# A change to a kernel

A Trainium2 kernel in raw Bass. Each change is traced through the code before it is run; then its result is given, and at the end why.

## The inputs

From the reference program:

~~~python
D_MODEL = 1024
BATCH = 1
SEQ = 256
DEPTH = 1
CHUNK = 64
N_META = 16
Q_BLOCK = 128
ROPE_THETA = 10000.0
NORM_EPS = 1e-6
NEG_INF = -1e30
FOX_HEADS = 8
FOX_HEAD_DIM = 64
DSA_HEADS = 8
Q_RANK = 256
KV_RANK = 128
QK_NOPE_DIM = 64
QK_ROPE_DIM = 32
V_HEAD_DIM = 64
IDX_HEADS = 4
IDX_HEAD_DIM = 64
IDX_ROPE_DIM = 32
IDX_TOPK_MAX = 256
N_EXPERTS = 32
TOP_K = 4
D_EXPERT = D_MODEL
SWIGLU_ALPHA = 1.702
SWIGLU_LIMIT = 7.0
EXPERT_BLOCK = 128
FOX_WIDTH = FOX_HEADS * FOX_HEAD_DIM
DSA_WIDTH = DSA_HEADS * V_HEAD_DIM
IN_SPLITS = (FOX_WIDTH, FOX_WIDTH, FOX_WIDTH, FOX_HEADS, Q_RANK, KV_RANK, QK_ROPE_DIM, IDX_HEAD_DIM, IDX_HEADS, D_MODEL, D_MODEL)
D_IN = sum(IN_SPLITS)
kernel_name = 'hybrid_fox_dsa_moe_meta_layer'
_drawn_inputs = setup_inputs
def setup_inputs(seed: int = 0) -> dict:
    key = jax.random.key(seed)
    ks = jax.random.split(key, 24)
    f32 = jnp.float32
    L = DEPTH
    def nrm(k, shape, scale):
        return jax.random.normal(k, shape, f32) * scale
    def gain(k, shape):
        return 1.0 + 0.02 * jax.random.normal(k, shape, f32)
    return {
        'x': nrm(ks[0], (BATCH, SEQ, D_MODEL), 1.0),
        'meta_tokens': nrm(ks[1], (N_META, D_MODEL), 1.0),
        'norm_mix_g': gain(ks[2], (L, D_MODEL)),
        'w_in': nrm(ks[3], (L, D_MODEL, D_IN), D_MODEL ** -0.5),
        'b_forget': nrm(ks[4], (L, FOX_HEADS), 0.1),
        'q_norm_g': gain(ks[5], (L, Q_RANK)),
        'w_uq': nrm(ks[6], (L, Q_RANK, DSA_HEADS * (QK_NOPE_DIM + QK_ROPE_DIM)), Q_RANK ** -0.5),
        'kv_norm_g': gain(ks[7], (L, KV_RANK)),
        'w_uk': nrm(ks[8], (L, DSA_HEADS, QK_NOPE_DIM, KV_RANK), KV_RANK ** -0.5),
        'w_uv': nrm(ks[9], (L, DSA_HEADS, KV_RANK, V_HEAD_DIM), KV_RANK ** -0.5),
        'w_qidx': nrm(ks[10], (L, Q_RANK, IDX_HEADS * IDX_HEAD_DIM), Q_RANK ** -0.5),
        'kidx_ln_g': gain(ks[11], (L, IDX_HEAD_DIM)),
        'kidx_ln_b': nrm(ks[12], (L, IDX_HEAD_DIM), 0.02),
        'w_branch_a': nrm(ks[13], (L, FOX_WIDTH, D_MODEL), FOX_WIDTH ** -0.5),
        'w_branch_b': nrm(ks[14], (L, DSA_WIDTH, D_MODEL), DSA_WIDTH ** -0.5),
        'w_out': nrm(ks[15], (L, D_MODEL, D_MODEL), D_MODEL ** -0.5),
        'norm_ffn_g': gain(ks[16], (L, D_MODEL)),
        'w_router': nrm(ks[17], (L, D_MODEL, N_EXPERTS), D_MODEL ** -0.5),
        'b_router': nrm(ks[18], (L, N_EXPERTS), 0.01),
        'w_gate_up': nrm(ks[19], (L, N_EXPERTS, D_MODEL, 2 * D_EXPERT), D_MODEL ** -0.5),
        'b_gate_up': nrm(ks[20], (L, N_EXPERTS, 2 * D_EXPERT), 0.01),
        'w_down': nrm(ks[21], (L, N_EXPERTS, D_EXPERT, D_MODEL), D_EXPERT ** -0.5),
        'b_down': nrm(ks[22], (L, N_EXPERTS, D_MODEL), 0.01),
        'norm_final_g': gain(ks[23], (D_MODEL,)),
    }
def setup_inputs(seed=0):
    import zlib
    import numpy as np
    out = dict(_drawn_inputs(seed))
    spreads = {}
    factors = {'kv_norm_g': 3.241, 'b_gate_up': 8.0, 'b_down': 8.0, 'norm_final_g': 2.904}
    for name, (base, spread) in spreads.items():
        noise = np.random.default_rng([zlib.crc32(name.encode()), seed]).standard_normal(out[name].shape)
        drawn = base * np.exp(spread * noise) if base else spread * noise
        out[name] = jnp.asarray(drawn.astype(out[name].dtype))
    for name, factor in factors.items():
        out[name] = (out[name] * factor).astype(out[name].dtype)
    return out
~~~

## The kernel

This version passes the check below. Parts that the changes do not touch are left out, as marked.

~~~python
import concourse.bass as bass
from concourse import mybir
from contextlib import ExitStack
P = 128
D = 1024
SEQ = 256
META = 16
KEYS = META + SEQ
CH = D // P
HEADS = 8
HD = 64
NOPE, ROPE = 64, 32
QK = NOPE + ROPE
QRANK, KVRANK = 256, 128
IH, ID = 4, 64
TOPK_SEL = 64
EXPERTS, TOPK = 32, 4
ARENA = 32352
CAP = 64
PAIRS = EXPERTS // 2
RCOLS = EXPERTS + 2
EPS = 1e-6
# ... lines 23 to 26 left out
MID = 8 + QRANK + KVRANK + ROPE + ID + IH
# ... lines 28 to 31 left out
TILES = [(P, META), (P, META + P), (META, 0)]
WIDTH = [META + P, META + 2 * P]
K_ID, K_LT, K_ONE, K_FM, K_CM, K_IOTA, K_COS, K_SIN = 0, 128, 256, 384, 656, 928, 992, 1040
K_THR = 1088
KCOLS = 1092
# ... lines 37 to 39 left out
GU_ROWS = 4
DN_ROWS = 2 * GU_ROWS
EWIDTH = GU_ROWS * 2 * D
ESLOT = 2 * NSLOT * SLOT // EWIDTH
GU_LOADS = CH // GU_ROWS
EXPERT_LOADS = GU_LOADS + 1
# ... lines 46 to 48 left out
QWIDTH = EWIDTH // QUARTERS
UNROLL = 2
TURN_LOADS = 2 * UNROLL * EXPERT_LOADS
TURN_USES = TURN_LOADS // ESLOT
# ... lines 53 to 59 stand in the diff
KEPT_EXPERT = 2 * UNROLL * KEPT_TURN + 1
# ... lines 61 to 65 left out
BIAS_TURN = KEPT_TURN + 1
# ... lines 67 to 69 left out
V_MIX, V_FFN, V_Q, V_KV, V_ROWS = 0, 8, 16, 18, 19
# ... lines 71 to 105 left out
def build(nc, x, meta, w_in, b_forget, w_uq, w_uk, w_uv, w_qidx, kln_g, kln_b, w_a, w_b, w_out,
# ... lines 107 to 114 left out
    with ctx:
        def sb(name, cols, dt=f32):
            return ctx.enter_context(nc.sbuf_tensor(name, [P, cols], dt))
        def sem(name):
            return ctx.enter_context(nc.semaphore(name))
        ring = sb("ring", NSLOT * SLOT)
        kst = sb("kst", KCOLS)
        h1 = sb("h1", 2 * D)
        vT = sb("vT", V_ROWS)
# ... lines 124 to 127 left out
        st = sb("st", 64)
# ... lines 129 to 136 left out
        def take(n):
            at[0] += n
            assert at[0] <= ARENA, at[0]
            return arena[:, at[0] - n:at[0]]
# ... lines 141 to 197 left out
        prm = [late[:, 512 + n * P:512 + (n + 1) * P] for n in range(2)]
# ... lines 199 to 205 stand in the diff
        braw = [hT[32 * n:32 * n + EXPERTS, D:2 * D] for n in (1, 2)]
# ... lines 207 to 212 left out
        xg = squares.rearrange("p (c j) -> p c j", c=CH)
        pick = take(2 * P).rearrange("p (t j) -> p t j", t=2)
        pickg = take(4 * CAP).rearrange("p (e t j) -> p e t j", e=2, t=2)
# ... lines 216 to 224 left out
        bdn = arena[0:EXPERTS, kept_at[at_merged]:kept_at[at_merged] + D]
# ... lines 226 to 232 stand in the diff
        gfin = more[:, 3 * D:4 * D]
        ident = kst[:, K_ID:K_ID + P]
# ... lines 235 to 238 left out
        iota = kst[:, K_IOTA:K_IOTA + CAP]
        thr = kst[:, K_THR:K_THR + SEQ // CAP]
        cos = kst[:, K_COS:K_COS + 48].rearrange("p (t n) -> p t n", t=3)
        sin = kst[:, K_SIN:K_SIN + 48].rearrange("p (t n) -> p t n", t=3)
        psum = ctx.enter_context(nc.psum_tensor("psum", [P, 8 * 512], f32))
# ... lines 244 to 249 stand in the diff
        s_vec2 = sem("latent_vectors_loaded")
        s_idn = sem("identity_loaded")
        s_kst = sem("constants_loaded")
        s_bias = sem("biases_loaded")
        s_mixw = sem("small_mixer_weights_loaded")
        s_btf = sem("biases_transposed")
        s_bT = sem("biases_in_sbuf")
# ... lines 257 to 300 left out
        s_hss = sem("h_squares_summed")
# ... lines 302 to 308 stand in the diff
        s_rank = sem("ranks_counted")
# ... lines 310 to 313 left out
        s_np = sem("pass_count_ready")
# ... lines 315 to 322 stand in the diff
        s_pick = sem("pick_ready")
        s_pkg = sem("gated_picks_ready")
        s_gath = sem("pair_gathered")
        s_xg0 = sem("first_quarter_of_first_gather_in_sbuf")
        s_xg = sem("gathered_in_sbuf")
        s_pgf = sem("gated_pick_transposed")
        s_pgt = sem("gated_pick_in_sbuf")
        s_glu = sem("glu_clamped")
        s_lin = sem("features_of_odd_expert_out_of_psum")
        s_low = sem("features_of_even_expert_out_of_psum")
# ... lines 333 to 347 stand in the diff
        s_ach = sem("scalar_step")
# ... lines 349 to 367 left out
        def cols(first, n):
            return slice(first, first + n) if isinstance(first, int) else bass.ds(first, n)
        def strided(row, c, j):
            return row.rearrange("q (b p j) -> q b j p", p=P, j=j)[:, c // j, c % j, :]
        def slot(n):
            return ring[:, (n % NSLOT) * SLOT:(n % NSLOT + 1) * SLOT]
        def eslot(k):
            home, n = divmod(k % ESLOT, ESLOT // 2)
            return (ring if home else more)[:, n * EWIDTH:(n + 1) * EWIDTH]
# ... lines 377 to 390 left out
        def _(sp):
# ... lines 392 to 548 left out
                    whole_pass(b)
# ... lines 550 to 557 stand in the diff
# ... lines 558 to 563 left out
            for dst, src in ((bfor, b_forget), (klng, kln_g), (klnb, kln_b), (brt, b_router)):
                pool.dma_start(dst[:], src.broadcast_to([P, dst.shape[1]])).then_inc(s_late, 16)
            pool.dma_start(kst[:, P:KCOLS], consts[:, P:KCOLS]).then_inc(s_kst, 16)
# ... lines 567 to 583 left out
        def _(sc):
# ... lines 585 to 679 left out
            for i, (b, t, h) in enumerate(ITEMS):
# ... lines 681 to 687 left out
                if i % 2 == 1:
                    name = ("gate", i // 2)
                    dst = (gaS if i < 16 else gbS)[:, i // 2 % CH, :]
# ... lines 691 to 695 left out
# ... lines 696 to 710 stand in the diff
                              bias=st[:, 24 + t:25 + t]).then_inc(s_rex, 1)
            sc.wait_ge(s_np, 1)
            n_pass = sc.value_load(npi[0:1, 0:1], min_val=1, max_val=SEQ // CAP)
            def rows_out(tb, o, home, read=None):
                slot_done(sc, tb, o)
                if read is not None:
                    sc.wait_ge(s_act, read)
                sc.activation(gl.rearrange("q (b j p) -> q b j p", p=P, j=DN_ROWS),
                              banks(home, home + 2).rearrange("q (b p j) -> q b j p", p=P, j=DN_ROWS),
                              ACT.Copy).then_inc(s_gl, 1)
# ... lines 721 to 755 stand in the diff
                              ACT.Copy).then_inc(s_bT, 1)
                sigmoid(b * EXPERTS)
# ... lines 758 to 762 left out
                sc.activation(gT, bank[1][0:EXPERTS, 0:2 * P], ACT.Copy).then_inc(s_gT, 1)
# ... lines 764 to 767 left out
                tb = sc.snap(b * TURNS + (TURNS - 1))
                expert_pair(tb, 0, False)
# ... lines 770 to 787 stand in the diff
# ... lines 788 to 792 left out
            def scaled(dst, src, vec, cols):
                return v.tensor_tensor(dst, src, vec.unsqueeze(2).broadcast_to([P] + cols), ALU.mult)
# ... lines 795 to 824 left out
            def scaled_features(t):
                rows, col = TILES[t]
                wait_emptied(dve, ("xT", t, 1))
                dve.wait_ge(s_rb, t + 1)
# ... lines 829 to 834 stand in the diff
                          job_bank("vec")[:, V_FFN:V_Q].rearrange("p (j b) -> p b j", j=GU_ROWS))
            empty_end(v.tensor_copy(vT[:, 0:V_FFN], job_bank("vec")[:, 0:V_FFN]), "vec")
# ... lines 837 to 976 left out
            for m in range(4):
# ... lines 978 to 986 left out
# ... lines 987 to 1009 stand in the diff
            msk = rk[:, 192:256]
            def add_projected(t, n):
                name = ("out", t, n)
                wait_filled(dve, name)
                dst = h1[:, t * D + 512 * n:t * D + 512 * (n + 1)]
                empty_end(v.tensor_tensor(dst, dst, job_bank(name), ALU.add), name)
            def features_out(t, n):
                name = ("hT", t, n)
                wait_filled(dve, name)
                src = job_bank(name).rearrange("p (c k) -> p c k", c=4)
# ... lines 1020 to 1027 stand in the diff
                dve.wait_ge(s_hri, t + 1)
            def choose(t):
# ... lines 1030 to 1039 left out
                v.tensor_scalar(st[:, 24 + t:25 + t], m8[:, 0:1], -1.0, None, ALU.mult).then_inc(s_rmx, 1)
            def rank_tile(t):
                dve.wait_ge(s_rank, t + 1)
# ... lines 1043 to 1049 stand in the diff
            add_projected(1, 0)
# ... lines 1051 to 1062 left out
            link(v.tensor_reduce(st[:, 49:50], st[:, 52:56], AX.X, ALU.add))
            v.tensor_copy(npi[:], st[:, 49:50]).then_inc(s_np, 1)
# ... lines 1065 to 1071 stand in the diff
                dve.wait_ge(s_rex, 2)
# ... lines 1073 to 1075 left out
                mlink(v.tensor_tensor(gt3, ex.rearrange("p (t e) -> p t e", t=2),
# ... lines 1077 to 1082 stand in the diff
                    step[0] += 1
# ... lines 1084 to 1098 stand in the diff
                    return v.tensor_tensor(dst.rearrange("p (m j) -> p m j", m=8), src,
                                           bias[:, m:m + 8, cols(e, 1)].broadcast_to([P, 8, CAP]), ALU.add)
                dve.wait_ge(s_tf, x + 1)
                mlink(with_bias(glu, rows[:, :, 0:CAP], 0))
                if read is None:
                    mlink(with_bias(lin, rows[:, :, CAP:2 * CAP], 8))
                else:
                    with_bias(lin, rows[:, :, CAP:2 * CAP], 8).then_inc(read, 1)
                v.tensor_scalar(glu, glu, 7.0, None, ALU.min).then_inc(s_glu, 1)
                if read is not None:
                    dve.wait_ge(read, count)
                mlink(v.tensor_scalar(lin, lin, 7.0, -7.0, ALU.min, ALU.max))
            def activated(mlink, x, glu=glu):
# ... lines 1112 to 1176 stand in the diff
                    mlink = expert_steps(dve.snap(b * PASS_STEPS + j * TURN_STEPS + FIRST_STEPS))
                    for u in range(UNROLL):
                        expert_pair(mlink, tb, u, j, False)
                j = TURNS - 1
# ... lines 1181 to 1197 stand in the diff
            tr = nc.tensor.transpose
            def loaded(n):
                pe.wait_ge(slot_loaded[n % NSLOT], 16 * (n // NSLOT + 1))
            def used(last, n):
                last.then_inc(wide_used[n % ESLOT], 1)
# ... lines 1203 to 1511 left out
            def route(t, n):
                wait_emptied(pe, ("hT", t, n))
                wrv = wr[:].rearrange("p (c e) -> p c e", c=CH)
                for c in range(4 * n, 4 * n + 4):
                    ins = mm(bank[7 - t][:, 0:EXPERTS], hT[:, c, t * P:(t + 1) * P], wrv[:, c, :],
# ... lines 1517 to 1531 stand in the diff
            for t in range(2):
# ... lines 1533 to 1562 left out
            residual_features(1, 1)
# ... lines 1564 to 1570 stand in the diff
            mm(rb[:, 96:128], ltri, mk[1], start=False, stop=False)
            mm(rb[:, 128:160], ones, mk[1], start=False, stop=True).then_inc(s_rank, 1)
# ... lines 1573 to 1588 stand in the diff
                idx = GU_LOADS + o
# ... lines 1590 to 1593 left out
# ... lines 1594 to 1608 stand in the diff
                        arrived(tb, o + k)
                        if o + k == GU_LOADS - 1 and e == 1:
                            pe.wait_ge(s_ahead, ahead[1])
                    if c == CH - 1:
                        before_end()
                    idx = GU_LOADS + o + k
                    w = eslot(idx)[:, 2 * j * D:2 * (j + 1) * D]
                    is_kept = kept is not None and k == 1 and j >= KEPT_FROM[kept]
                    if is_kept and kept == 0 and j == KEPT_FROM[0]:
                        pe.wait_ge(s_kept, kept_loads[0])
                    for n in range(2):
                        for h in range(2):
                            part = w[:, h * D + n * 512:h * D + (n + 1) * 512]
                            if is_kept:
                                piece = kept_at[KEPT_BASE[kept] + (j - KEPT_FROM[kept]) * 4 + 2 * h + n]
# ... lines 1624 to 1644 stand in the diff
                else:
                    arrived(tb, o)
                idx = GU_LOADS + o
# ... lines 1648 to 1692 stand in the diff
# ... lines 1693 to 1695 left out
                elif left == 0 and q == QUARTERS - 1:
                    pe.wait_ge(s_seventh, ahead[0])
                elif q < QUARTERS - 1:
                    pe.wait_ge(quarter_loaded[left, q], ahead[0])
                else:
                    pe.wait_ge(wide_loaded[idx % ESLOT], b * (16 * PASS_USES) + 16 * PASS_USES)
            def end_down(idx, b, c0, c1, home, rows):
                for c in range(c0, c1):
                    end_part(idx, c, CH, b)
                    ins = down_chunk(c, eslot(idx)[:, c * D:(c + 1) * D], c == 0, c == CH - 1, home, rows)
                    if c % 2 == 1:
                        used(ins, idx)
            def last_pair(tb, b):
                u = UNROLL - 1
# ... lines 1710 to 1761 stand in the diff
                    expert_pair(tb, u, False, u)
                for t in range(2):
# ... lines 1764 to 1777 stand in the diff
                        expert_pair(tb, u)
# ... lines 1779 to 1787 stand in the diff
# ... lines 1788 to 1797 left out
    half = ROPE // 2
    inv = (np.float32(10000.0) ** (-np.arange(half, dtype=np.float32) / np.float32(half))).astype(np.float32)
    for t, (rows, col) in enumerate(TILES):
# ... lines 1801 to 1826 left out
~~~

## The check

Each version is built for the chip and then run in the instruction-level simulator with its race detector on. The run must end, and the outputs must be finite and agree with the reference within bounds. A version can fail by a data race, a semaphore race, a deadlock, NaN or inf, wrong values, a read of memory that it has not written, or a refusal by the build. The simulator fills memory that was never written with NaN and refuses most reads of bytes that still belong to an earlier tile.

## Change 1, to the kernel above

~~~diff
--- before.py
+++ after.py
@@ -53,7 +53,7 @@
 TURNS = PAIRS // UNROLL
 KEPT_TURN = 5
 PIECE = 512
-KEPT_FROM = (1, 2)
+KEPT_FROM = (1, 1)
 KEPT_PIECES = [(GU_ROWS - j) * 2 * D // PIECE for j in KEPT_FROM]
 KEPT_BASE = (KEPT_PIECES[1], 0)
 KEPT_LOADS = 5
@@ -199,7 +199,6 @@
         pM = [late[0:META, 1024 * n:1024 * n + 2 * SEQ].rearrange("p (u k) -> p u k", u=2) for n in range(2)]
         logf = logf.rearrange("p (a n) -> p a n", a=4)
         at[0] = 0
-        hs = take(2 * D).rearrange("p (t n) -> p t n", t=2)
         hT = take(2 * D)
         gl, glu, lin = hT[:, 0:D], hT[:, D:D + 512], hT[:, D + 512:2 * D]
         sg = gl[:, 0:512]
@@ -226,7 +225,10 @@
         pickgT = wr[:]
         glu_end, pickgT_end = squares[:, 0:512], squares[:, 512:512 + 2 * P]
         gT = kst[0:EXPERTS, K_LT:K_LT + 2 * P]
+        ident_once = kst[:, K_ONE:K_ONE + P]
         yr = kst[:, K_FM:K_FM + 512]
+        unused = yr
+        zeros, eps = st[:, 40:42], st[:, 62:63]
         OUT_COLS = (slice(0, 256), slice(256, D))
         fin = more[:, 0:2 * D].rearrange("p (t n) -> p t n", t=2)
         spare = more[:, 2 * D:3 * D]
@@ -244,6 +246,9 @@
         bank = [psum[:, n * 512:(n + 1) * 512] for n in range(8)]
         def banks(a, b):
             return psum[:, a * 512:b * 512]
+        ODD, EVEN, SUMS = 0, 2, 4
+        def total(t):
+            return banks(SUMS + 2 * t, SUMS + 2 * t + 2)
         s_x = [sem(f"x_tile{t}_loaded") for t in range(3)]
         s_first = sem("first_half_of_first_weights_loaded")
         s_vec = sem("feature_vectors_loaded")
@@ -302,7 +307,6 @@
         s_hms = sem("h_mean_square_ready")
         s_hsd = sem("h_deviation_ready")
         s_hri = sem("h_scale_ready")
-        s_hs = sem("h_scaled")
         s_three = sem("third_quarter_of_projection_done")
         s_half = sem("first_half_of_projection_done")
         s_rt = sem("router_products_ready")
@@ -315,8 +319,6 @@
         s_bdn = sem("down_biases_loaded")
         s_gzf = sem("gates_transposed")
         s_gT = sem("gates_by_expert_in_sbuf")
-        s_bm = sem("gated_down_biases_ready")
-        s_ba = [sem(f"down_biases_of_tile{t}_added") for t in range(2)]
         s_gl = sem("gate_up_rows_in_sbuf")
         s_tf = sem("gate_up_transposed")
         s_pick0 = sem("first_pick_ready")
@@ -333,15 +335,13 @@
         s_sig = sem("sigmoid_ready")
         s_act = sem("activation_ready")
         s_y = sem("down_rows_in_sbuf")
-        s_sc = sem("rows_scattered")
-        s_acc = [sem(f"rows_of_tile{t}_added") for t in range(2)]
+        s_sum = [sem(f"rows_of_tile{t}_complete_in_psum") for t in range(2)]
+        s_begun = sem("pass_begun")
         s_fss = sem("final_squares_summed")
-        s_fms = sem("final_mean_square_ready")
         s_fsd = sem("final_deviation_ready")
         s_fri = sem("final_scale_ready")
-        s_bank = sem("first_bank_of_tile_holds_last_rows")
-        s_fg = sem("rows_of_tile1_times_gain")
-        s_fin = sem("output_rows_of_tile0_ready")
+        s_fg = sem("rows_of_tile0_times_gain")
+        s_fin0 = sem("output_rows_of_tile0_ready")
         s_fin1 = sem("output_rows_of_tile1_ready")
         s_out = sem("output_stored")
         s_dch = sem("vector_step")
@@ -550,8 +550,8 @@
             sp.wait_ge(wide_used[0], n_pass * (QUARTERS * PASS_USES))
             sp.dma_start(gfin, norm_final_g.rearrange("(a n) -> a n", a=1).broadcast_to([P, D])).then_inc(s_gfin, 16)
             for n, col in enumerate(OUT_COLS):
-                sp.wait_ge(s_fin, n + 1)
-                sp.dma_start(out[0, 0:P, col], fin[:, 0, col]).then_inc(s_out, 16)
+                sp.wait_ge(s_fin1, n + 1)
+                sp.dma_start(out[0, P:2 * P, col], fin[:, 1, col]).then_inc(s_out, 16)
             sp.wait_ge(s_out, 64)
         @block.gpsimd
         def _(pool):
@@ -696,15 +696,14 @@
             sc.activation(st[:, 60:61], st[:, 61:62], ACT.Sqrt)
             for t in range(2):
                 for n in range(2):
+                    k = 2 * t + n
                     wait_emptied(sc, ("out", t, n))
-                sc.activation(hs[:, t, :], h1[:, t * D:(t + 1) * D], ACT.Square,
-                              accum_out=st[:, 20 + t:21 + t]).then_inc(s_hss, 1)
+                    sc.activation(unused, h1[:, 512 * k:512 * (k + 1)], ACT.Square,
+                                  accum_out=st[:, 36 + k:37 + k]).then_inc(s_hss, 1)
+                    sc.wait_ge(s_hss, k + 1)
                 sc.wait_ge(s_hms, t + 1)
-                sc.activation(st[:, 22 + t:23 + t], st[:, 22 + t:23 + t], ACT.Sqrt).then_inc(s_hsd, 1)
-                sc.wait_ge(s_hri, t + 1)
-                sc.activation(hs[:, t, :].rearrange("q (b j p) -> q b j p", p=P, j=GU_ROWS),
-                              h1[:, t * D:(t + 1) * D].rearrange("q (b p j) -> q b j p", p=P, j=GU_ROWS),
-                              ACT.Copy, scale=st[:, 22 + t:23 + t]).then_inc(s_hs, 1)
+                sc.activation(st[:, 22 + t:23 + t], st[:, 22 + t:23 + t], ACT.Sqrt, scale=1.0 / D,
+                              bias=eps).then_inc(s_hsd, 1)
             for t in range(2):
                 sc.wait_ge(s_rmx, t + 1)
                 sc.activation(rk[:, 64 + 32 * t:96 + 32 * t], rk[:, 32 * t:32 * t + 32], ACT.Exp,
@@ -721,35 +720,39 @@
             def sigmoid(x, src=glu):
                 sc.wait_ge(s_glu, x + 1)
                 sc.activation(sg, src, ACT.Sigmoid, scale=1.702).then_inc(s_sig, 1)
-            def pick_out(x, home, dst=pickgT):
-                sc.wait_ge(s_pgf, x + 1)
-                sc.activation(dst[0:CAP, :], bank[home][0:CAP, 0:2 * P], ACT.Copy)
-                sc.activation(dst[CAP:2 * CAP, :], bank[home][0:CAP, 0:2 * P], ACT.Copy).then_inc(s_pgt, 1)
+            def pick_out(home, col=0, dst=pickgT):
+                src = bank[home][0:CAP, col:col + 2 * P]
+                sc.activation(dst[0:CAP, :], src, ACT.Copy)
+                sc.activation(dst[CAP:2 * CAP, :], src, ACT.Copy).then_inc(s_pgt, 1)
             def down_out(tb, o, home):
                 slot_done(sc, tb, o)
                 sc.activation(yr, bank[home], ACT.Copy).then_inc(s_y, 1)
             def expert_pair(tb, u, last):
                 a = tb * (2 * UNROLL) + 2 * u
                 o = 2 * EXPERT_LOADS * u
-                rows_out(tb, o + 1, 2, a + 1)
-                pick_out(a, 7)
+                rows_out(tb, o + 1, ODD, a + 1)
                 if last:
-                    pick_out(a + 1, 6, pickgT_end)
+                    sc.wait_ge(s_pgf, a + 2)
+                    pick_out(EVEN + 1)
+                    pick_out(EVEN + 1, 2 * P, pickgT_end)
                     sigmoid(a + 1, glu_end)
-                    down_out(tb, o + 2, 1)
-                    down_out(tb, o + 3, 0)
+                    down_out(tb, o + 2, EVEN)
+                    down_out(tb, o + 3, ODD)
                     return
-                down_out(tb, o + 2, 1)
+                sc.wait_ge(s_pgf, a + 1)
+                pick_out(EVEN + 1)
+                down_out(tb, o + 2, EVEN)
                 sigmoid(a + 1)
-                rows_out(tb, o + 4, 2, a + 2)
-                pick_out(a + 1, 7)
-                down_out(tb, o + 5, 1)
+                rows_out(tb, o + 4, EVEN, a + 2)
+                sc.wait_ge(s_pgf, a + 2)
+                pick_out(ODD + 1)
+                down_out(tb, o + 5, ODD)
                 sigmoid(a + 2)
             with sc.Fori(0, n_pass) as b:
-                sc.wait_ge(s_low, b * PAIRS + 1)
+                sc.wait_ge(s_begun, b + 1)
                 for n in range(2):
                     sc.dma_start(braw[n], b_gu[0, :, n * D:(n + 1) * D]).then_inc(s_bias, 16)
-                rows_out(sc.snap(b * TURNS), -1, 6)
+                rows_out(sc.snap(b * TURNS), -1, EVEN)
                 sc.wait_ge(s_btf, b + 1)
                 sc.activation(biasT[:].rearrange("p (h n) -> p h n", h=2),
                               banks(0, 2).rearrange("p (h n) -> p h n", h=2)[:, :, 0:CH * EXPERTS],
@@ -770,18 +773,16 @@
                 expert_pair(tb, 1, True)
             sc.activation(st[:, 60:61], st[:, 61:62], ACT.Sqrt)
             for t in range(2):
-                sc.wait_ge(s_acc[t], n_pass * EXPERTS)
-                sc.activation(spare, h1[:, t * D:(t + 1) * D], ACT.Square,
-                              accum_out=st[:, 28 + t:29 + t]).then_inc(s_fss, 1)
+                sc.wait_ge(s_sum[t], n_pass)
+                sc.activation(spare, total(t), ACT.Square, accum_out=st[:, 28 + t:29 + t]).then_inc(s_fss, 1)
                 sc.wait_ge(s_fss, t + 1)
-            sc.wait_ge(s_fms, 1)
-            sc.activation(st[:, 30:32], st[:, 30:32], ACT.Sqrt).then_inc(s_fsd, 1)
+            sc.activation(st[:, 30:32], st[:, 28:30], ACT.Sqrt, scale=1.0 / D, bias=eps).then_inc(s_fsd, 1)
             sc.wait_ge(s_fri, 1)
             sc.wait_ge(s_fg, 1)
             for n, col in enumerate(OUT_COLS):
-                sc.activation(fin[:, 1, col], fin[:, 1, col], ACT.Copy, scale=st[:, 31:32]).then_inc(s_fin1, 1)
-                sc.wait_ge(s_fin1, n + 1)
-                sc.dma_start(out[0, P:2 * P, col], fin[:, 1, col]).then_inc(s_out, 16)
+                sc.activation(fin[:, 0, col], fin[:, 0, col], ACT.Copy, scale=st[:, 30:31]).then_inc(s_fin0, 1)
+                sc.wait_ge(s_fin0, n + 1)
+                sc.dma_start(out[0, 0:P, col], fin[:, 0, col]).then_inc(s_out, 16)
         @block.vector
         def _(dve):
             v = nc.vector
@@ -829,6 +830,8 @@
                 v.tensor_tensor(xnT[:, :, col:col + rows], xr[:, :, t * P:(t + 1) * P],
                                 bank[7 - t][:, 0:P].unsqueeze(1).broadcast_to([P, CH, P]), ALU.mult).then_inc(s_xn, 1)
             dve.wait_ge(s_clear, 1)
+            v.memset(zeros, 0.0)
+            v.memset(eps, EPS)
             input_scale(0)
             wait_filled(dve, "vec")
             v.tensor_copy(vT[:, V_FFN:V_Q].rearrange("p (b j) -> p b j", j=GU_ROWS),
@@ -987,23 +990,23 @@
                 v.tensor_tensor(a, a, b_, ALU.add).then_inc(s_mg, 1)
             rk3 = rank[:].rearrange("p (t e) -> p t e", t=2)
             gt3 = gates[:].rearrange("p (t e) -> p t e", t=2)
-            def pick_tile(t, col):
-                return v.tensor_tensor(pick[:, t, :].rearrange("p (e j) -> p e j", e=2),
-                                       iota.unsqueeze(1).broadcast_to([P, 2, CAP]),
-                                       rk3[:, t, col].unsqueeze(2).broadcast_to([P, 2, CAP]), ALU.is_equal)
-            def pick_pair(col):
-                pick_tile(0, col)
-                return pick_tile(1, col)
+            def pick_tile(t, first):
+                for e in range(2):
+                    ins = v.tensor_scalar(pick[:, t, e * CAP:(e + 1) * CAP], iota, rk3[:, t, cols(first + e, 1)],
+                                          st[:, 22 + t:23 + t], ALU.is_equal, ALU.mult)
+                return ins
+            def pick_pair(first):
+                pick_tile(0, first)
+                return pick_tile(1, first)
             def gathered_first(n):
                 dve.wait_ge(s_gath, n * 2 + 1)
                 for k in range(2):
                     scaled(xg[:, 2 * k:2 * k + 2, :], bank[0][:, 256 * k:256 * (k + 1)].rearrange("p (c j) -> p c j", c=2),
                            vT[:, V_FFN + 2 * k:V_FFN + 2 * k + 2], [2, P]).then_inc(s_xg if k else s_xg0, 1)
-            def gathered(n, first=0):
-                for k in range(first, 2):
-                    dve.wait_ge(s_gath, n * 2 + (k + 1))
-                    scaled(xg[:, 4 * k:4 * k + 4, :], bank[k].rearrange("p (c j) -> p c j", c=4),
-                           vT[:, V_FFN + 4 * k:V_FFN + 4 * k + 4], [4, P]).then_inc(s_xg, 1)
+            def gathered(n, k, home):
+                dve.wait_ge(s_gath, n * 2 + (k + 1))
+                scaled(xg[:, 4 * k:4 * k + 4, :], bank[home].rearrange("p (c j) -> p c j", c=4),
+                       vT[:, V_FFN + 4 * k:V_FFN + 4 * k + 4], [4, P]).then_inc(s_xg, 1)
             lg = rk[:, 0:64].rearrange("p (t e) -> p t e", t=2)
             ex = rk[:, 64:128]
             wk = rk[:, 128:192]
@@ -1020,8 +1023,8 @@
                 empty_end(scaled(hT[:, 4 * n:4 * n + 4, t * P:(t + 1) * P], src,
                                  vT[:, V_FFN + 4 * n:V_FFN + 4 * n + 4], [4, P]), name)
             def row_scale(t):
-                dve.wait_ge(s_hss, t + 1)
-                v.tensor_scalar(st[:, 22 + t:23 + t], st[:, 20 + t:21 + t], 1.0 / D, EPS, ALU.mult,
+                dve.wait_ge(s_hss, 2 * t + 2)
+                v.tensor_tensor(st[:, 22 + t:23 + t], st[:, 36 + 2 * t:37 + 2 * t], st[:, 37 + 2 * t:38 + 2 * t],
                                 ALU.add).then_inc(s_hms, 1)
                 dve.wait_ge(s_hsd, t + 1)
                 v.reciprocal(st[:, 22 + t:23 + t], st[:, 22 + t:23 + t]).then_inc(s_hri, 1)
@@ -1043,7 +1046,7 @@
                 v.scalar_tensor_tensor(rk3[:, t, 0:EXPERTS], bank[7][:, 64 + 32 * t:96 + 32 * t], RANK0,
                                        msk[:, 32 * t:32 * t + 32], ALU.add, ALU.mult).then_inc(s_rkt, 1)
                 dve.wait_ge(s_rkt, t + 1)
-                pick_tile(t, slice(0, 2)).then_inc(s_pick0, 1)
+                pick_tile(t, 0).then_inc(s_pick0, 1)
             add_projected(0, 0)
             add_projected(0, 1)
             features_out(0, 0)
@@ -1065,7 +1068,7 @@
             dve.wait_ge(s_np, 1)
             n_pass = dve.value_load(npi[0:1, 0:1], min_val=1, max_val=SEQ // CAP)
             bias = biasT[:].rearrange("p (m e) -> p m e", e=EXPERTS)
-            STEPS, FIRST_STEPS = 3, 1 + 4 + 4
+            STEPS, FIRST_STEPS = 3, 1 + 4 + 3
             TURN_STEPS = 2 * UNROLL * STEPS
             PASS_STEPS = FIRST_STEPS + (EXPERTS - 1) * STEPS + 1
             def gate_weights(mlink, b):
@@ -1077,6 +1080,7 @@
                                       st[:, 26:28].unsqueeze(2).broadcast_to([P, 2, EXPERTS]), ALU.mult))
                 dve.wait_ge(s_bT, b + 1)
                 v.tensor_scalar(gz, gt3, st[:, 50:51], None, ALU.mult)
+                v.tensor_scalar(ident_once, ident, st[:, 50:51], None, ALU.mult)
             def expert_steps(first):
                 step = [0]
                 def mlink(ins):
@@ -1084,15 +1088,13 @@
                     ins.then_inc(s_moe, 1)
                     dve.wait_ge(s_moe, first + step[0])
                 return mlink
-            def picks(mlink, g, pair):
+            def picks(g, pair):
                 for e in range(2):
                     for t in range(2):
-                        ins = v.tensor_tensor(pickg[:, e, t, :], pick[:, t, e * CAP:(e + 1) * CAP],
-                                              gt3[:, t, cols(pair + e, 1)].broadcast_to([P, CAP]), ALU.mult)
+                        ins = v.tensor_scalar(pickg[:, e, t, :], iota, rk3[:, t, cols(pair + e, 1)],
+                                              gt3[:, t, cols(pair + e, 1)], ALU.is_equal, ALU.mult)
                 ins.then_inc(s_pkg, 1)
-                dve.wait_ge(s_pkg, g + 1)
-                pick_pair(cols(pair + 2, 2)).then_inc(s_pick, 1)
-                dve.wait_ge(s_pick, g + 1)
+                pick_pair(pair + 2).then_inc(s_pick, 1)
             def clamped(mlink, x, e, home, read=None, count=None, glu=glu):
                 rows = banks(home, home + 2).rearrange("p (m j) -> p m j", m=8)
                 def with_bias(dst, src, m):
@@ -1112,65 +1114,37 @@
                 dve.wait_ge(s_sig, x + 1)
                 mlink(v.scalar_tensor_tensor(lin, lin, 1.0, glu, ALU.add, ALU.mult))
                 v.tensor_tensor(glu, lin, sg, ALU.mult).then_inc(s_act, 1)
-            def add_rows(x):
-                for t in range(2):
-                    dve.wait_ge(s_sc, x * 2 + (t + 1))
-                    half = h1[:, t * D:(t + 1) * D]
-                    v.tensor_tensor(half, half, banks(4 + 2 * t, 6 + 2 * t), ALU.add).then_inc(s_acc[t], 1)
-                for t in range(2):
-                    dve.wait_ge(s_acc[t], x + 1)
-            def add_last_rows(x, b):
-                for t in range(2):
-                    for n in range(2):
-                        if n == 0:
-                            dve.wait_ge(s_bank, b * 2 + (t + 1))
-                        else:
-                            dve.wait_ge(s_sc, x * 2 + (t + 1))
-                        part = h1[:, t * D + n * 512:t * D + (n + 1) * 512]
-                        ins = v.tensor_tensor(part, part, bank[4 + 2 * t + n], ALU.add)
-                    ins.then_inc(s_acc[t], 1)
-                for t in range(2):
-                    dve.wait_ge(s_acc[t], x + 1)
-            def expert_pair(mlink, tb, u, j, last, b=None):
+            def expert_pair(mlink, tb, u, j, last):
                 g = tb * UNROLL + u
                 x = tb * (2 * UNROLL) + 2 * u
                 pair = j * (2 * UNROLL) + 2 * u
-                picks(mlink, g, pair)
+                picks(g, pair)
                 if last:
-                    clamped(mlink, x + 1, pair + 1, 4, s_lin, g + 1, glu_end)
+                    clamped(mlink, x + 1, pair + 1, ODD, s_lin, g + 1, glu_end)
                     activated(mlink, x + 1, glu_end)
                     mlink(v.tensor_scalar(rank[:], rank[:], -float(CAP), None, ALU.add))
-                    add_rows(x)
-                    add_last_rows(x + 1, b)
                     return
-                gathered(g + 1)
-                add_rows(x)
-                clamped(mlink, x + 1, pair + 1, 4, s_lin, g + 1)
+                gathered(g + 1, 0, EVEN)
+                gathered(g + 1, 1, ODD)
+                clamped(mlink, x + 1, pair + 1, ODD, s_lin, g + 1)
                 activated(mlink, x + 1)
-                clamped(mlink, x + 2, pair + 2, 2, s_low, g + 2)
-                add_rows(x + 1)
+                clamped(mlink, x + 2, pair + 2, EVEN, s_low, g + 2)
                 activated(mlink, x + 2)
             with dve.Fori(0, n_pass) as b:
                 gathered_first(b * PAIRS)
-                gathered(b * PAIRS, 1)
+                gathered(b * PAIRS, 1, 1)
                 mlink = expert_steps(dve.snap(b * PASS_STEPS))
-                v.memset(st[:, 51:52], 0.0).then_inc(s_low, 1)
+                v.memset(st[:, 51:52], 0.0).then_inc(s_begun, 1)
                 mlink(v.tensor_scalar(rk3[:, :, EXPERTS:RCOLS], rk3[:, :, 0:2], -float(CAP), None, ALU.add))
                 gate_weights(mlink, b)
                 x = b * EXPERTS
-                clamped(mlink, x, 0, 4)
+                clamped(mlink, x, 0, EVEN, s_low, b * PAIRS + 1)
                 activated(mlink, x)
                 with dve.Fori(0, BIAS_TURN) as j:
                     tb = dve.snap(b * TURNS + j)
                     mlink = expert_steps(dve.snap(b * PASS_STEPS + j * TURN_STEPS + FIRST_STEPS))
                     for u in range(UNROLL):
                         expert_pair(mlink, tb, u, j, False)
-                for t in range(2):
-                    dve.wait_ge(s_bm, b * 2 + (t + 1))
-                    half = h1[:, t * D:(t + 1) * D]
-                    v.tensor_tensor(half, half, banks(4 + 2 * t, 6 + 2 * t), ALU.add).then_inc(s_ba[t], 1)
-                for t in range(2):
-                    dve.wait_ge(s_ba[t], b + 1)
                 v.memset(st[:, 50:51], 0.0)
                 with dve.Fori(BIAS_TURN, TURNS - 1) as j:
                     tb = dve.snap(b * TURNS + j)
@@ -1181,17 +1155,16 @@
                 tb = dve.snap(b * TURNS + j)
                 mlink = expert_steps(dve.snap(b * PASS_STEPS + j * TURN_STEPS + FIRST_STEPS))
                 expert_pair(mlink, tb, 0, j, False)
-                expert_pair(mlink, tb, 1, j, True, b)
+                expert_pair(mlink, tb, 1, j, True)
             dve.wait_ge(s_gfin, 16)
-            v.tensor_tensor(fin[:, 1, :], h1[:, D:2 * D], gfin, ALU.mult).then_inc(s_fg, 1)
-            dve.wait_ge(s_fss, 2)
-            v.tensor_scalar(st[:, 30:32], st[:, 28:30], 1.0 / D, EPS, ALU.mult, ALU.add).then_inc(s_fms, 1)
+            dve.wait_ge(s_fss, 1)
+            v.tensor_tensor(fin[:, 0, :], total(0), gfin, ALU.mult).then_inc(s_fg, 1)
             dve.wait_ge(s_fsd, 1)
             v.reciprocal(st[:, 30:32], st[:, 30:32]).then_inc(s_fri, 1)
             dve.wait_ge(s_fri, 1)
             for col in OUT_COLS:
-                v.scalar_tensor_tensor(fin[:, 0, col], h1[:, col], st[:, 30:31], gfin[:, col],
-                                       ALU.mult, ALU.mult).then_inc(s_fin, 1)
+                v.scalar_tensor_tensor(fin[:, 1, col], total(1)[:, col], st[:, 31:32], gfin[:, col],
+                                       ALU.mult, ALU.mult).then_inc(s_fin1, 1)
         @block.tensor
         def _(pe):
             mm = nc.tensor.matmul
@@ -1517,15 +1490,17 @@
                              start=c == 0, stop=c == CH - 1)
                 if n == 1:
                     ins.then_inc(s_rt, 1)
-            def gather(k):
+            def tokens_of(t, c):
+                return strided(h1[:, t * D:(t + 1) * D], c, GU_ROWS)
+            def gather(k, home):
                 for c in range(4):
                     for t in range(2):
-                        ins = mm(bank[k][:, c * P:(c + 1) * P], hs[:, t, (4 * k + c) * P:(4 * k + c + 1) * P],
+                        ins = mm(bank[home][:, c * P:(c + 1) * P], tokens_of(t, 4 * k + c),
                                  pick[:, t, :], start=t == 0, stop=t == 1)
                 ins.then_inc(s_gath, 1)
             def gather_first(t, k):
                 for c in range(4):
-                    ins = mm(bank[k][:, c * P:(c + 1) * P], hs[:, t, (4 * k + c) * P:(4 * k + c + 1) * P],
+                    ins = mm(bank[k][:, c * P:(c + 1) * P], tokens_of(t, 4 * k + c),
                              pick[:, t, :], start=t == 0 and c == 0, stop=t == 1 and c == 3)
                 if t == 1:
                     ins.then_inc(s_gath, 1)
@@ -1564,7 +1539,6 @@
             route(1, 0)
             route(1, 1)
             pe.wait_ge(s_pick0, 1)
-            pe.wait_ge(s_hs, 1)
             wait_emptied(pe, last_jobs[0])
             gather_first(0, 0)
             pe.wait_ge(s_mask, 2)
@@ -1573,16 +1547,19 @@
             wait_emptied(pe, last_jobs[1])
             gather_first(0, 1)
             pe.wait_ge(s_pick0, 2)
-            pe.wait_ge(s_hs, 2)
             gather_first(1, 0)
             pe.wait_ge(s_np, 1)
             n_pass = pe.value_load(npi[0:1, 0:1], min_val=1, max_val=SEQ // CAP)
             gather_first(1, 1)
             for n in range(2, ROT):
                 wait_emptied(pe, last_jobs[n])
-            def features(x, home):
+            for n in range(4):
+                mm(bank[SUMS + n][:, 0:2], ident, zeros, start=True, stop=True)
+            def features(x, home, begun=None):
                 pe.wait_ge(s_gl, x + 1)
                 for m in range(CH):
+                    if begun is not None and m == CH - 1:
+                        pe.wait_ge(s_bT, begun)
                     ins = tr(bank[home + m // 4][:, (m % 4) * P:(m % 4 + 1) * P], gl[:, m * P:(m + 1) * P], ident)
                 ins.then_inc(s_tf, 1)
             def arrived(tb, o):
@@ -1594,15 +1571,14 @@
             def first_half(o):
                 left = PASS_LOADS - 1 - (TURNS - 1) * TURN_LOADS - GU_LOADS - o
                 pe.wait_ge(half_loaded[left], ahead[0])
-            def gate_up(tb, o, e, home, fresh, between, before_end, kept=None, ending=False,
-                        first_pass_rows=None):
+            def gate_up(tb, o, e, home, before_end, kept=None, ending=False, first_rows=None, first_whole=None):
                 for c in range(CH):
                     k, j = divmod(c, GU_ROWS)
-                    if c == 0 and first_pass_rows is not None:
-                        pe.wait_ge(s_xg0, first_pass_rows)
-                    elif c == (2 if first_pass_rows is not None else 0) or c == 4:
-                        if fresh is not None:
-                            pe.wait_ge(s_xg, fresh + (c // 4 + 1))
+                    if first_rows is not None:
+                        if c == 0:
+                            pe.wait_ge(s_xg0, first_rows)
+                        elif c == 2 or c == 4:
+                            pe.wait_ge(s_xg, first_whole + c // 4 + 1)
                     if ending and j == 0:
                         first_half(o + k)
                     if j == (GU_ROWS // 2 if ending else 0):
@@ -1624,21 +1600,19 @@
                                 part = arena[:, piece:piece + PIECE]
                             ins = mm(bank[home + n][h * CAP:(h + 1) * CAP, :], xg[:, c, e * CAP:(e + 1) * CAP],
                                      part, start=c == 0, stop=c == CH - 1)
-                        if c == n == 0 and first_pass_rows is not None:
+                        if c == n == 0 and first_rows is not None:
                             ins.then_inc(s_eighth, 1)
                     used(ins, idx)
-                    if c == 3 and between is not None:
-                        between()
-            def pick_rows(x, e, home=7):
+            def pick_rows(e, home, col=0):
                 for t in range(2):
-                    ins = tr(bank[home][0:CAP, t * P:(t + 1) * P], pickg[:, e, t, :], ident)
+                    ins = tr(bank[home][0:CAP, col + t * P:col + (t + 1) * P], pickg[:, e, t, :], ident)
                 ins.then_inc(s_pgf, 1)
-            def down_chunk(c, w, first, last, home=1, rows=glu):
+            def down_chunk(c, w, first, last, home, rows=glu):
                 for n in range(2):
                     ins = mm(bank[home][n * CAP:(n + 1) * CAP, :], rows[:, c * CAP:(c + 1) * CAP],
                              w[:, n * 512:(n + 1) * 512], start=first, stop=last)
                 return ins
-            def down(tb, o, x, ending=False):
+            def down(tb, o, x, home, ending=False):
                 pe.wait_ge(s_act, x + 1)
                 if ending:
                     first_half(o)
@@ -1648,45 +1622,45 @@
                 for c in range(CH):
                     if ending and c == CH // 2:
                         arrived(tb, o)
-                    ins = down_chunk(c, eslot(idx)[:, c * D:(c + 1) * D], c == 0, c == CH - 1)
+                    ins = down_chunk(c, eslot(idx)[:, c * D:(c + 1) * D], c == 0, c == CH - 1, home)
                     if c % 2 == 1:
                         used(ins, idx)
-            def scatter(x, picked=pickgT, each_bank=False):
+            def add_to_sum(t, n, rows, values):
+                return mm(bank[SUMS + 2 * t + n], rows, values, start=False, stop=False, skip_group_check=True)
+            def scatter(x, picked=pickgT, complete=False):
                 pe.wait_ge(s_pgt, x + 1)
                 pe.wait_ge(s_y, x + 1)
                 for t in range(2):
                     for n in range(2):
-                        ins = mm(bank[4 + 2 * t + n], picked[n * CAP:(n + 1) * CAP, t * P:(t + 1) * P],
-                                 yr[n * CAP:(n + 1) * CAP, :], start=True, stop=True)
-                        if each_bank and n == 0:
-                            ins.then_inc(s_bank, 1)
-                    ins.then_inc(s_sc, 1)
+                        ins = add_to_sum(t, n, picked[n * CAP:(n + 1) * CAP, t * P:(t + 1) * P],
+                                         yr[n * CAP:(n + 1) * CAP, :])
+                    if complete:
+                        ins.then_inc(s_sum[t], 1)
             ahead, passes, kept_loads = [None, None], [None], [None]
             def expert_pair(tb, u, ending=False, kept=None):
                 g = tb * UNROLL + u
                 x = tb * (2 * UNROLL) + 2 * u
                 o = 2 * EXPERT_LOADS * u
-                def odd_features():
-                    pe.wait_ge(s_acc[0], x + 1)
-                    features(x + 1, 4)
-                def even_gates():
+                def picks_ready():
+                    pe.wait_ge(s_low, g + 1)
                     pe.wait_ge(s_pkg, g + 1)
-                def even_rows_added():
-                    for t in range(2):
-                        pe.wait_ge(s_acc[t], x + 1)
-                pe.wait_ge(s_low, g + 1)
-                gate_up(tb, o, 1, 2, None, None, even_gates, kept, ending)
-                pick_rows(x, 0)
-                down(tb, o + 2, x, ending)
-                pe.wait_ge(s_pick, g + 1)
-                gather(0)
-                pe.wait_ge(s_y, x + 1)
-                gather(1)
+                    pe.wait_ge(s_pick, g + 1)
+                def odd_features_read():
+                    pe.wait_ge(s_lin, g + 1)
+                gate_up(tb, o, 1, ODD, picks_ready, kept, ending)
+                gather(0, EVEN)
+                pick_rows(0, EVEN + 1)
+                pe.wait_ge(s_gl, x + 2)
+                gather(1, ODD)
+                pe.wait_ge(s_xg, g * 2 + 3)
+                down(tb, o + 2, x, EVEN, ending)
+                pe.wait_ge(s_xg, g * 2 + 4)
+                features(x + 1, ODD)
                 scatter(x)
-                gate_up(tb, o + 3, 0, 2, g * 2 + 2, odd_features, even_rows_added, None, ending)
-                pick_rows(x + 1, 1)
-                down(tb, o + 5, x + 1, ending)
-                features(x + 2, 2)
+                gate_up(tb, o + 3, 0, EVEN, odd_features_read, None, ending)
+                pick_rows(1, ODD + 1)
+                down(tb, o + 5, x + 1, ODD, ending)
+                features(x + 2, EVEN)
                 scatter(x + 1)
             def end_part(idx, c, parts, b):
                 left, q = PASS_LOADS - 1 - idx, c * QUARTERS // parts
@@ -1710,52 +1684,53 @@
                 g = tb * UNROLL + u
                 x = tb * (2 * UNROLL) + 2 * u
                 first = PASS_LOADS - ESLOT
-                pe.wait_ge(s_low, g + 1)
                 for c in range(CH):
                     k, j = divmod(c, GU_ROWS)
                     idx = first + k
                     end_part(idx, j, GU_ROWS, b)
                     if c == CH - 1:
+                        pe.wait_ge(s_low, g + 1)
                         pe.wait_ge(s_pkg, g + 1)
                     for n in range(2):
                         for h in range(2):
-                            ins = mm(bank[2 + n][h * CAP:(h + 1) * CAP, :], xg[:, c, CAP:2 * CAP],
+                            ins = mm(bank[ODD + n][h * CAP:(h + 1) * CAP, :], xg[:, c, CAP:2 * CAP],
                                      eslot(idx)[:, (2 * j + h) * D + n * 512:(2 * j + h) * D + (n + 1) * 512],
                                      start=c == 0, stop=c == CH - 1)
                     used(ins, idx)
-                pick_rows(x, 0)
-                pick_rows(x + 1, 1, 6)
-                features(x + 1, 4)
+                pick_rows(0, EVEN + 1)
+                pick_rows(1, EVEN + 1, 2 * P)
+                features(x + 1, ODD)
                 pe.wait_ge(s_act, x + 1)
-                end_down(first + 2, b, 0, CH, 1, glu)
+                end_down(first + 2, b, 0, CH, EVEN, glu)
                 pe.wait_ge(s_act, x + 2)
-                end_down(first + 3, b, 0, CH // 4, 0, glu_end)
                 pe.wait_ge(s_lin, g + 1)
+                end_down(first + 3, b, 0, CH // 4, ODD, glu_end)
                 scatter(x)
-                end_down(first + 3, b, CH // 4, CH, 0, glu_end)
-                for t in range(2):
-                    pe.wait_ge(s_acc[t], x + 1)
+                end_down(first + 3, b, CH // 4, CH, ODD, glu_end)
                 scatter(x + 1, pickgT_end, True)
                 pe.wait_ge(s_pick, g + 1)
-                gather(0)
-                gather(1)
+                gather(0, 0)
+                gather(1, 1)
             with pe.Fori(0, n_pass) as b:
                 x = pe.snap(b * EXPERTS)
                 ahead[0] = pe.snap(b * 16 + 16)
                 ahead[1] = pe.snap(b * 32 + 32)
                 arrivals = (QUARTERS, 1, 1)
                 passes[0] = [pe.snap(b * (16 * n) + 16 * n) for n in arrivals]
+                kept_loads[0] = pe.snap(b * (16 * KEPT_LOADS) + 16 * KEPT_LOADS)
                 def biases_loaded():
-                    pe.wait_ge(s_bias, b * 32 + 32)
-                kept_loads[0] = pe.snap(b * (16 * KEPT_LOADS) + 16 * KEPT_LOADS)
-                gate_up(pe.snap(b * TURNS), -GU_LOADS, 0, 6, x, None, biases_loaded,
-                        first_pass_rows=pe.snap(b + 1))
+                    pe.wait_ge(s_bias, ahead[1])
+                gate_up(pe.snap(b * TURNS), -GU_LOADS, 0, EVEN, biases_loaded, first_rows=pe.snap(b + 1),
+                        first_whole=x)
                 bias_features()
-                features(x, 4)
+                features(x, EVEN, b + 1)
                 with pe.Fori(0, KEPT_TURN) as j:
                     tb = pe.snap(b * TURNS + j)
                     for u in range(UNROLL):
                         expert_pair(tb, u)
+                for t in range(2):
+                    for n in range(2):
+                        add_to_sum(t, n, ident_once, h1[:, t * D + n * 512:t * D + (n + 1) * 512])
                 passes[0] = None
                 tb = pe.snap(b * TURNS + KEPT_TURN)
                 for u in range(UNROLL):
@@ -1764,14 +1739,10 @@
                     ins = tr(bank[1][0:EXPERTS, t * P:(t + 1) * P], gz[:, t, :], ident)
                 ins.then_inc(s_gzf, 1)
                 pe.wait_ge(s_bdn, ahead[0])
-                for t in range(2):
-                    pe.wait_ge(s_acc[t], x + 4 * BIAS_TURN)
                 pe.wait_ge(s_gT, b + 1)
                 for t in range(2):
                     for n in range(2):
-                        ins = mm(bank[4 + 2 * t + n], gT[:, t * P:(t + 1) * P], bdn[:, n * 512:(n + 1) * 512],
-                                 start=True, stop=True)
-                    ins.then_inc(s_bm, 1)
+                        add_to_sum(t, n, gT[:, t * P:(t + 1) * P], bdn[:, n * 512:(n + 1) * 512])
                 with pe.Fori(BIAS_TURN, TURNS - 1) as j:
                     tb = pe.snap(b * TURNS + j)
                     for u in range(UNROLL):
@@ -1779,9 +1750,6 @@
                 tb = pe.snap(b * TURNS + (TURNS - 1))
                 expert_pair(tb, 0, True)
                 last_pair(tb, b)
-                for t in range(2):
-                    pe.wait_ge(s_acc[t], x + EXPERTS)
-                    pe.wait_ge(s_ba[t], b + 1)
 _INS = ['x', 'meta_tokens', 'w_in', 'b_forget', 'w_uq', 'w_uk', 'w_uv', 'w_qidx', 'kidx_ln_g', 'kidx_ln_b',
         'w_branch_a', 'w_branch_b', 'w_out', 'norm_mix_g', 'norm_ffn_g', 'q_norm_g', 'kv_norm_g',
         'w_router', 'b_router', 'w_gate_up', 'b_gate_up', 'w_down', 'b_down', 'norm_final_g']
~~~

### Trace

1. The hunks in order.
 - `KEPT_FROM` goes from (1, 2) to (1, 1); `KEPT_LOADS` stays 5.
 - `hs` (2048 arena columns) is dropped, so `hT` moves down.
 - New names: `ident_once` (kst 256:384), `unused` = `yr` (kst 384:896), `zeros` (st 40:42), `eps` (st 62). Banks become `ODD` 0-1, `EVEN` 2-3, `SUMS` 4-7.
 - Semaphores out: `s_hs`, `s_bm`, `s_ba`, `s_sc`, `s_acc`, `s_fms`, `s_bank`, `s_fin`. In: `s_sum`, `s_begun`, `s_fin0`.
 - Scalar: h1 squares by halves; the sqrt applies 1/D and eps; `pick_out` and `expert_pair` use the new banks; the tail reads `total(t)`.
 - Vector: `pick` carries the row scale, `pickg` comes from `iota`, row additions are gone, `FIRST_STEPS` is 8, and `ident_once` is written.
 - Tensor: gathers read h1; rows, residual and down biases accumulate in banks 4-7.

2. Kept pieces. (4-1)·2048/512 = 12 each, 24 in all against 20 before: 4·512 = 2048 more columns, exactly the size of `hs`. `KEPT_BASE` = (12, 0), with no overlap. Is five still the right number of kept loads, given that rows went from 3+2 to 3+3? The loads and `kept_at` are in lines left out, so this stays undecided. The older overlays under the moved `hT` are also unseen.

3. Row scale. Scalar squares k = 0, 1 into st 36, 37. `dve.wait_ge(s_hss, 2 * t + 2)` is 2, then 4, and matches four increments. The write to `unused` is serialised by `sc.wait_ge(s_hss, k + 1)`. `yr` ends at 896, below K_IOTA at 928. `eps` was written by Vector before `s_hms`, on which Scalar waits. `pick_tile` reads st 22+t after `dve.wait_ge(s_hri, t + 1)`. Whether unseen lines use st 36:42 or 62 is not shown.

4. Gather. The old `hs` column (4k+c)·128+p was h1[512·b + 4p + j]; `strided(..., c, GU_ROWS)` selects the same elements with a step of 4. Scaling the pick column by the token's scale gives the same product. Nothing writes h1 in the loop any more. `s_pick0` comes from Vector after its h1 additions, covering the removed `s_hs` waits.

5. Seeding banks 4-7. The four `start=True` products of `ident` and `zeros` clear the bits of each bank in all quadrants and set columns 0:2 over zero. The first `add_to_sum` then adds to 0 there and overwrites elsewhere, as the Trainium skill's PSUM page describes for first_mm over a whole bank. Could they meet Vector still reading ranks or logits in banks 6-7? `pe.wait_ge(s_np, 1)` follows those reads, and `wait_emptied` covers the other jobs. Later printed loop matmuls with start=True use banks 0-3 only, so the sums' bits survive all passes.

6. Does `gT` (kst 128:384, partitions 0-31) destroy `ident_once`? PE reads `ident_once` after turn 4; the `gz` transposes, `s_gzf` and Scalar's `gT` write come later in PE order. The next pass rewrites `ident_once` only after Vector saw `s_gath`, behind PE's `gT` reads. The `ones` matrix it replaces was last used for `s_rank`, already waited on. In later passes st 50 is 0, by the `memset` after the bias loop, so the residual and biases add nothing again.

7. First trip, b = 0. Gathers sit in banks 0 and 1. Vector's `gathered_first` and `gathered(0, 1, 1)` bring `s_xg` to 2; `s_begun` = 1 lets Scalar load `braw`. PE `gate_up` fills banks 2-3, waiting `s_xg0` 1, `s_xg` 1 at c=2 and 2 at c=4, and `s_bias` 32 at c=7. Bias transposes go to banks 0-1; `features(0, EVEN, 1)` waits `s_bT` 1 before its last transpose, so banks 0-1 are free for `ODD`. Scalar issues `rows_out` before the bias copy, and neither needs that last transpose, so no cycle forms.

8. Pair g = 0, PE. `gate_up` on ODD stops at c=7 for `s_low` 1, `s_pkg` 1, `s_pick` 1; Vector reaches these after `activated`, whose sigmoid Scalar issues before its `rows_out`. `gather(0, EVEN)` writes bank 2 after the `s_low` read; `pick_rows` writes bank 3. `s_gl` 2 frees bank 0 for `gather(1, ODD)`. `s_xg` 3 frees bank 2 for `down`; `s_xg` 4 frees bank 0 for `features(1, ODD)`. `scatter(0)` waits `s_pgt` 1 and `s_y` 1, so banks 2 and 3 have been read before `gate_up` EVEN. `s_lin` 1 precedes `pick_rows(1, ODD + 1)` and `down` in bank 0; `s_gl` 3 precedes `features(2, EVEN)`; `scatter(1)` closes banks 0-1 for the next pair.

9. WAR on shared SBUF. `xg` is rewritten after `s_gath`, behind the odd `gate_up` in PE order. `glu` is rewritten after `s_tf`, behind `down`. `pickg` for the next pair is written after `s_tf` of the even features, behind both `pick_rows`. `gl` is rewritten after `s_act`, which follows the last `sg` read. The dropped wait between `pickg` and `pick` protected nothing now: `pickg` no longer reads `pick`.

10. Counts. `s_low`: 1 first plus 15 pairs = 16 = PAIRS. `s_xg`: 2 + 30 = 32. `s_gath`: 32 per pass after the first two. `s_moe`: rank 1, gates 4, then 2 + 1 = 8 = FIRST_STEPS; 31·3, plus 1 for the rank shift, equals PASS_STEPS. A middle pair g = 7 waits `s_xg` 17 and 18, from `gathered(8, ...)`, where 2 + 14 came before. These agree.

11. Middle insert. After turn 5, the `gz` transposes use bank 1, already read by Scalar because `scatter` waited on `s_pgt`; `s_gT` precedes the next ODD matmul. The removed `s_acc` waits guarded banks that only PE now touches in the loop.

12. Last pair. Both gated picks go to bank 3 (columns 0:256 and 256:512) after `s_low`; Scalar waits `s_pgf` a+2 before either copy, so no read meets a transpose. `glu_end` and `pickgT_end` alias `xg`, whose reads ended before `s_tf` and `s_pgf`. `s_lin` precedes bank 0. `yr` is rewritten only after `slot_done`, behind `scatter(x)`. The trailing gathers use banks 0-1 after `s_y` and `s_lin`.

13. Tail. `s_sum[t]` reaches n_pass. Scalar reads banks 4-5 while PE may still write 6-7. Vector reads 4-5 after `s_fss` 1, and 6-7 after `s_fsd`, which follows Scalar's read of them. `scalar_tensor_tensor` has one PSUM input. Four stores bring `s_out` to 64.

14. Weighing. The new Vector operands are legal: the pointer-scalar pairs of `tensor_scalar` are SBUF columns, treated as fp32 like the rest. The riskiest new access is gather into live expert banks, closed by `s_low`, `s_gl` and the two `s_xg` waits. The remaining doubts are the unseen kept loads, arena overlay and st columns. The forecast is a pass.

Verdict before the run: it passes the check (chance of passing: 81 in 100).

### Result

The version passed the check.

## Why change 1 passed

A near version deadlocked:

~~~text
DeadlockException: Deadlock detected!
simulate(): machine quiescent with 26 timeline(s) still parked — deadlock:
  Core 0: DVE waits for an instruction of its own.
  The program has branches, so an instruction said to be still to come may never run.
  Core 0: DVE is stuck at I-5282 (FusedRegOps, just before kernel.py:1101): vector_expert_step (Sem240) is 9 and must be >= 10. DVE I-1986 (TensorScalarPtr, kernel.py:1138) adds 1 on each pass of its loop, and DVE is stuck in that loop at I-5282; 41 more instructions would add to it.
  Core 0: PL is stuck at I-5227 (EventSemaphore, just after kernel.py:582): barrier_Po
~~~

From that version to this one:

~~~diff
--- before.py
+++ after.py
@@ -1069,5 +1069,5 @@
             n_pass = dve.value_load(npi[0:1, 0:1], min_val=1, max_val=SEQ // CAP)
             bias = biasT[:].rearrange("p (m e) -> p m e", e=EXPERTS)
-            STEPS, FIRST_STEPS = 3, 1 + 4 + 4
+            STEPS, FIRST_STEPS = 3, 1 + 4 + 3
             TURN_STEPS = 2 * UNROLL * STEPS
             PASS_STEPS = FIRST_STEPS + (EXPERTS - 1) * STEPS + 1
~~~

The place where the near version broke is the vector step count. By the code, `mlink` adds 1 to `s_moe` and waits for `first + step[0]`, so every `expert_steps(first)` must equal the increments already made. The old first call, `clamped(mlink, x, 0, 4)`, had no `read`, so glu, lin and the final clamp of lin were each linked: three, plus one in `activated`, four. The new call, `clamped(mlink, x, 0, EVEN, s_low, b * PAIRS + 1)`, sends the lin addition to `s_low`: two, plus one, three. With one rank step and four gate steps the opening makes 8 increments, and `FIRST_STEPS = 3, 1 + 4 + 3` says so.

The near version kept 9. At b = 0, j = 0 its first `mlink` raises the semaphore from 8 to 9 and waits for 9 + 1 = 10: "is 9 and must be >= 10", with DVE waiting on itself. That vector_expert_step is `s_moe` is likely, its declaration being left out. The adder named fits the rank step at the head of the pass; the stall fits the first link of `clamped`.

Each later expert links three, and the last pair links the rank shift: 8 + 93 + 1 = 102 = `PASS_STEPS`. In the expert pairs the bank handovers are held by `s_low`, `s_gl`, `s_xg` and `s_lin`, and by the `s_pgt` and `s_y` waits in `scatter`.

The trace in hindsight. The forecast was right. Step 10 decided it: rank 1, gates 4, then 2 + 1 gives 8, and 8 + 31·3 + 1 = 102. Recounted, no count is false. Step 8 is loose in one phrase: `s_low` 1 comes from the lin addition in `clamped`, before `activated`, and only `s_pkg` and `s_pick` come after it; its conclusion stands. The four gate steps rest partly on left-out lines of `gate_weights`; the near run supports them, since 9 after one further link means 8 before it. Step 2's kept loads and arena overlay, and step 3's unseen uses of st 36:42 and 62, were left open; the pass settles them for the simulator on this input only. Step 5 spoke of printed matmuls, `bias_features` being left out. Whether the kernel runs cleanly on a chip is not run.

To carry over. When a call starts passing a semaphore that takes an increment away from a counted chain, recount the chain and every constant built on it, here `FIRST_STEPS` and, through it, `PASS_STEPS`.
